# A change to a kernel

A Trainium2 kernel in raw Bass. Each change is traced through the code before it is run; then its result is given, and at the end why.

## The inputs

From the reference program:

~~~python
D_MODEL = 2048
BATCH = 1
SEQ = 256
DEPTH = 1
CTX_LEN = 256
GRID_W = 64
HEAD_DIM = 128
DA_HEADS = 8
DA_HALF = HEAD_DIM // 2
MLA_HEADS = 8
MLA_NOPE = 128
MLA_ROPE = 64
MLA_V = 128
Q_RANK = 384
KV_RANK = 256
ROPE_DIM = 64
ROPE_BASE = 10000.0
D_FF = 5632
CONV_W = 3
N_MOD = 6
EPS = 1e-6
Q_BLOCK = 128
DA_WIDTH = DA_HEADS * HEAD_DIM
MLA_WIDTH = MLA_HEADS * MLA_V
MIX_WIDTH = DA_WIDTH + MLA_WIDTH
MLA_QK = MLA_NOPE + MLA_ROPE
IN_WIDTH = 3 * DA_WIDTH + Q_RANK + KV_RANK + MLA_ROPE
DA_SCALE = 1.0 / math.sqrt(DA_HALF)
MLA_SCALE = 1.0 / math.sqrt(MLA_QK)
DEPTH_2 = 2
DN_QK_HEADS = 8
DN_V_HEADS = 16
DN_DK = 128
DN_DV = 128
DN_CONV = 4
DN_CHUNK = 64
SW_HEADS = 8
SW_PATTERNS = ((128, 1), (512, 4), (2048, 16))
SW_GROUPS = 3
SW_BLOCK = 128
ROPE_THETA = 500000.0
ROPE_DIM_2 = HEAD_DIM // 4
SC_WIDTH = 3072
SC_CONV = 3
A_Q = DN_QK_HEADS * DN_DK
A_K = DN_QK_HEADS * DN_DK
A_V = DN_V_HEADS * DN_DV
A_Z = A_V
B_Q = SW_GROUPS * SW_HEADS * HEAD_DIM
B_Z = B_V
def setup_inputs(seed=0):
    out = dict(first_inputs(seed))
    for name, value in second_inputs(seed + 1).items():
        if name != "x":
            out[name + "_2"] = value
    return out
def setup_inputs(seed=0):
    import zlib
    import numpy as np
    out = dict(_drawn_inputs(seed))
    spreads = {}
    factors = {'norm1_w': 4.827,
     'q_norm_w': 8.0,
     'kv_norm_w': 8.0,
     'lambda_q1': 4.41,
     'lambda_q2': 64.0,
     'lambda_k2': 3.883,
     'subln_w': 3.724,
     'conv_b': 8.0,
     'norm2_w': 4.902}
    for name, (base, spread) in spreads.items():
        noise = np.random.default_rng([zlib.crc32(name.encode()), seed]).standard_normal(out[name].shape)
        drawn = base * np.exp(spread * noise) if base else spread * noise
        out[name] = __import__('jax').numpy.asarray(drawn.astype(out[name].dtype))
    for name, factor in factors.items():
        out[name] = (out[name] * factor).astype(out[name].dtype)
    return out
~~~

## The kernel

This version passes the check below. Parts that the changes do not touch are left out, as marked.

~~~python
import math
from contextlib import ExitStack
import numpy as np
import concourse.bass as bass
from concourse import mybir
F32 = mybir.dt.float32
F32R = mybir.dt.float32r
ALU = mybir.AluOpType
ACT = mybir.ActivationFunctionType
AX = mybir.AxisListType.X
P = 128
SEQ = 256
TILES = SEQ // P
D = 2048
KT = D // P
CHUNK = 512
# ... lines 17 to 21 left out
HD = 128
# ... lines 23 to 32 left out
DA_SCALE = 1.0 / math.sqrt(HALF)
MLA_SCALE = 1.0 / math.sqrt(NOPE + ROPE)
LAMBDA_INIT = 0.8 - 0.6 * math.exp(-0.3 * 0)
N_MOD = 6
DN_QK, DN_V, DN_D = 8, 16, 128
DN_CHUNK = 64
SW_GROUPS, SW_HEADS = 3, 8
# ... lines 40 to 44 left out
W_BQ = SW_GROUPS * SW_HEADS * HD
W_RAW = DN_V * DN_D + W_BQ + 3 * SW_HEADS * HD
SW_SCALE = HD ** -0.5
# ... lines 48 to 69 left out
        self.engine, self.sem, self.n, self.loop_at = engine, sem, 0, None
# ... lines 71 to 73 left out
        i, first, per_turn, start = self.loop_at
# ... lines 75 to 77 left out
    def done(self, instruction):
        self.n += 1
        instruction.then_inc(self.sem, 1)
        if self.loop_at is None:
            self.engine.wait_ge(self.sem, self.n)
        else:
            i, first, per_turn, _ = self.loop_at
            self.engine.wait_ge(self.sem, (i - first) * per_turn + self.n)
class Layer:
    def __init__(self, w, chunks, groups, pieces, accs, k0=0, both=False):
        self.w, self.chunks, self.groups, self.k0, self.both = w, chunks, groups, k0, both
# ... lines 89 to 94 left out
def build_program(nc, A, out):
    with ExitStack() as ctx:
        sems = {}
        def sem(name):
            if name not in sems:
                sems[name] = ctx.enter_context(nc.semaphore(name))
            return sems[name]
# ... lines 102 to 129 left out
        X = place("X", [P, TILES, D])
# ... lines 131 to 134 left out
        ident = place("ident_sb", [P, P])
# ... lines 136 to 144 left out
        ps = ctx.enter_context(nc.psum_tensor("ps", [P, 8, CHUNK], F32))
        pos = 0
        C = {}
# ... lines 148 to 194 left out
        def load_piece(sp, L, p, kt, n_k, c_at, ncols=CHUNK, i=None, step=0):
# ... lines 196 to 202 left out
        def load_chunk(sp, L, n, c_at, ncols=CHUNK, i=None, step=0, skip=0):
# ... lines 204 to 206 left out
        def split_hi(act, L, n, g, ncols=CHUNK, i=None, step=0):
# ... lines 208 to 211 left out
            nc.scalar.activation(w_hi[s][:, 0:n_k, 0:ncols], raw[s][:, 0:n_k, 0:ncols], ACT.Copy
                                 ).then_inc(sem("hi_done"), 1)
        def split_lo(dve, L, n, g, ncols=CHUNK, i=None, step=0):
# ... lines 215 to 220 left out
        def split_chunk(split, eng, L, n, ncols=CHUNK, i=None, step=0, hooks={}, skip=0):
# ... lines 222 to 233 left out
        def matmul_chunk(pe, L, n, c, acts, ncols=CHUNK, i=None, step=0, cstep=0, hooks={}, by_tile=False):
# ... lines 235 to 279 left out
        def chunk_done(eng, L, n, i=None, step=0):
            eng.wait_ge(sem("piece_used"), at(L.p0 + (n + 1) * L.per, i, step))
        def tile_of(buf, first=0):
# ... lines 283 to 316 left out
        def ada_sp(sp):
# ... lines 318 to 320 left out
            sp.dma_start(ident[:], A["const_ident"]).then_inc(sem("cols_in"), 16)
# ... lines 322 to 360 left out
        def ada_out(dve, chain, M):
            part, c = divmod(ADA_ORDER[M], ADA_COLS)
# ... lines 363 to 367 left out
            if part == 1:
                nc.vector.tensor_tensor(scol[:], both, pair(C["b_s1"]), ALU.add).then_inc(sem("cols_out"), 1)
                dve.wait_ge(sem("cols_out"), M + 1)
                chain.done(nc.vector.scalar_tensor_tensor(m1[:, kt, :], scol[:], 1.0, pair(C["norm1_w"]), ALU.add, ALU.mult))
            else:
                nc.vector.tensor_tensor(sh1[:, kt, :], both, pair(C["b_sh1"]), ALU.add).then_inc(sem("cols_out"), 1)
                dve.wait_ge(sem("cols_out"), M + 1)
        def z_place(j):
            quarter, r = divmod(j, 4)
# ... lines 377 to 380 left out
        def z_flip(pe, j):
# ... lines 382 to 386 left out
            for k in range(2):
                c = slice((kt + k) * P, (kt + k + 1) * P)
                for t in range(TILES):
                    src, right = (ctx_in[t][:, c], diag_c[:, t, :]) if of_ctx else (X[:, t, c], diag[:, t, :])
                    last = nc.tensor.matmul(ps[:, 7, (k * TILES + t) * P:(k * TILES + t + 1) * P], src, right,
                                            start=True, stop=True)
            last.then_inc(sem("flip_t"), 1)
        def z_copy(act, j):
            act.wait_ge(sem("flip_t"), j + 1)
            nc.scalar.activation(z_tile(j).rearrange("p k s -> p (k s)"), ps[:, 7, :], ACT.Copy).then_inc(sem("z_done"), 1)
# ... lines 397 to 399 left out
        def h_form(dve, j):
# ... lines 401 to 404 left out
            for k in range(2):
                last = nc.vector.tensor_scalar(tmp_f(j)[:, k, :], z_tile(j)[:, k, :], m1[:, kt + k, int(of_ctx):int(of_ctx) + 1],
                                               sh1[:, kt + k, int(of_ctx):int(of_ctx) + 1], ALU.mult, ALU.add)
# ... lines 408 to 412 left out
        def h_high(act, j):
            act.wait_ge(sem("flip_f"), j + 1)
            nc.scalar.activation(h_split(j)[0], tmp_f(j), ACT.Copy).then_inc(sem("flip_hi"), 1)
# ... lines 416 to 507 left out
        FLIPS = {"h": KT, "lat": 7, "mix": KT // 2, "n2": KT // 2, "n3": KT // 2,
                 "mix2": MIX_KT // 2, "n4": KT // 2}
        FLIP_BANKS = {"mix": 4, "n3": 4, "mix2": 2, "n4": 4}
# ... lines 511 to 524 left out
        def square_part(act, name, src, n, t, k, group=0, junk=None):
# ... lines 526 to 531 left out
        def x_squares(act, name, L, n, tiles=range(TILES)):
# ... lines 533 to 539 left out
        def sum_parts(dve, name, s_at, squares, group=0):
            dve.wait_ge(sem("norm_ss"), squares_until(name, squares))
            nc.vector.reduce_sum(stat[:, s_at:s_at + TILES], part[:, 8 * group:8 * group + 8].rearrange("p (t n) -> p t n", t=TILES),
                                 AX).then_inc(sem("x_part"), 1)
        def root_act(act, name, k, s_at, n=TILES):
            act.wait_ge(sem("x_part"), x_part_until("n3" if name == "fn" else name, k))
            nc.scalar.activation(stat[:, s_at:s_at + n], stat[:, s_at:s_at + n], ACT.Sqrt, bias=C["eps2" if name == "n3" else "eps"],
                                 scale=1.0 / D).then_inc(sem("norm_rms"), 1)
        def root_table(act, i):
            nc.scalar.activation(stat[:, 28 + i:29 + i], C["eps"], ACT.Sqrt)
        def norm_stats_act(act, name, srcs, n_ch, s_at):
# ... lines 551 to 554 left out
            nc.scalar.activation(stat[:, s_at:s_at + len(srcs)], stat[:, s_at:s_at + len(srcs)], ACT.Sqrt,
                                 bias=C["eps"], scale=1.0 / n_ch).then_inc(sem("norm_rms"), 1)
        sq = place("sq_scratch", [P, D], at=S0)
        def sq_scratch(n):
            return sq[:, 0:n]
        def norm_diag_dve(dve, name, n, s_at, chain, diag=diag):
            wait_rms(dve, name)
            chain.done(nc.vector.reciprocal(stat[:, s_at:s_at + n], stat[:, s_at:s_at + n]))
            for t in range(n):
                last = nc.vector.tensor_scalar(diag[:, t, :], ident[:], stat[:, s_at + t:s_at + t + 1], None, ALU.mult)
# ... lines 565 to 578 stand in the diff
            for j in range(n_pairs):
                flip_pair(pe, name, src, right, j)
        def flip_hooks(pe, L, name, src, right, first_wait, ready=None, first=0):
            n_pairs = FLIPS[name]
            flipped = [first]
            def until(n):
                while flipped[0] < min(n, n_pairs):
                    if ready:
                        ready(pe, flipped[0])
                    flip_pair(pe, name, src, right, flipped[0])
# ... lines 589 to 598 left out
        def flip_dve(dve, name, n_pairs, scale, shift, hi, lo, hooks={}):
# ... lines 600 to 604 left out
            for j in range(n_pairs):
# ... lines 606 to 610 left out
                for k in range(2):
# ... lines 612 to 614 left out
                    if shift is None:
                        last = nc.vector.tensor_scalar(f, src, scale(kt), None, ALU.mult)
                    else:
                        last = nc.vector.tensor_scalar(f, src, scale(kt), shift(kt), ALU.mult, ALU.add)
# ... lines 619 to 624 left out
        def flip_hi(act, name, pairs, scale, hi):
            for j in pairs:
                act.wait_ge(sem("flip_t"), flips_before(name) + j + 1)
                for k in [slice(0, 2)] if name in ("mix", "mix2") else [slice(0, 1), slice(1, 2)]:
                    last = nc.scalar.activation(hi[:, 2 * j + k.start:2 * j + k.stop, :], flipped_pair(name, j)[:, k, :], ACT.Copy,
                                                scale=scale(2 * j + k.start))
                last.then_inc(sem("flip_hi"), 1)
        def flip_lo(dve, name, pairs, scale, hi, lo):
            for j in pairs:
                dve.wait_ge(sem("flip_hi"), flips_before(name) + j + 1)
                for k in [slice(0, 2)] if name in ("mix", "mix2") else [slice(0, 1), slice(1, 2)]:
                    kt = slice(2 * j + k.start, 2 * j + k.stop)
                    last = nc.vector.scalar_tensor_tensor(lo[:, kt, :], flipped_pair(name, j)[:, k, :], scale(kt.start),
                                                          hi[:, kt, :].bitcast(F32), ALU.mult, ALU.subtract)
                last.then_inc(sem("flip_lo"), 1)
        def flip_act(act, name, n_pairs, hi):
            for j in range(n_pairs):
                act.wait_ge(sem("flip_f"), copies_before(name) + j + 1)
                nc.scalar.activation(hi[:, 2 * j:2 * j + 2, :], tmp_f(j), ACT.Copy).then_inc(sem("flip_hi"), 1)
# ... lines 644 to 647 left out
        def c_of(name, first=0):
# ... lines 649 to 691 left out
        def late_load(sp, n):
# ... lines 693 to 696 left out
            M, r = divmod(n, UNITS)
# ... lines 698 to 722 left out
        def proj_hi(act, p):
# ... lines 724 to 732 left out
            nc.scalar.activation(w_hi[s][:, 0:n_k, 0:ncols], raw[p % RAW_PROJ][:, 0:n_k, 0:ncols], ACT.Copy
# ... lines 734 to 748 left out
        def store_act(act, j):
# ... lines 750 to 762 left out
            nc.scalar.activation(stg[0][:, :, 0:w], ps[:, proj_pair(c):proj_pair(c) + 2, 0:w], ACT.Copy
# ... lines 764 to 787 left out
        def lat_stats(act, is_q):
# ... lines 789 to 794 left out
            nc.scalar.activation(cols, cols, ACT.Sqrt, bias=C["eps"], scale=1.0 / n).then_inc(sem("lat_rms"), 1)
# ... lines 796 to 807 left out
        def lat_flip(pe, ms):
# ... lines 809 to 811 left out
            for k, m in enumerate(ms):
                for t in range(TILES):
                    last = nc.tensor.transpose(ps[:, 7, (k * TILES + t) * P:(k * TILES + t + 1) * P], lat_source(m, t)[0], ident[:])
# ... lines 815 to 829 left out
        def lat_high(act, ms):
            for m in ms:
                act.wait_ge(sem("flip_f"), LAT0 + m + 1)
                nc.scalar.activation(lat_hi[m][:], lat_f[m % 2][:], ACT.Copy).then_inc(sem("flip_hi"), 1)
# ... lines 834 to 846 left out
        def late_unit(dve, chain, n):
            M, r = divmod(n, UNITS)
# ... lines 849 to 851 left out
            for k in range(2):
# ... lines 853 to 855 left out
                elif k == 0:
                    chain.done(nc.vector.scalar_tensor_tensor(acc, w, cs, acc, ALU.mult, ALU.add))
                else:
                    nc.vector.scalar_tensor_tensor(acc, w, cs, acc, ALU.mult, ALU.add).then_inc(sem("late_used"), 1)
            dve.wait_ge(sem("late_used"), n + 1)
        def late_total(pe, M):
            pe.wait_ge(sem("late_used"), UNITS * (M + 1))
            part, c = divmod(LATE_ORDER[M], ADA_COLS)
# ... lines 864 to 871 left out
        def late_out(dve, chain, M):
            part, c = divmod(LATE_ORDER[M], ADA_COLS)
# ... lines 874 to 881 left out
            nc.vector.tensor_tensor(C[name][:, kt], ps[:, 6, 0:2 * CT:2], C["b_" + name][:, kt], ALU.add
                                    ).then_inc(sem("cols_out"), 1)
            if part == 4 and c == ADA_COLS - 1:
                dve.wait_ge(sem("cols_out"), N_ADA + M + 1)
                chain.done(nc.vector.scalar_tensor_tensor(C["m2"], C["s2"], 1.0, C["norm2_w"], ALU.add, ALU.mult))
        def gate_out(dve, which, bank):
            dve.wait_ge(sem("gate_b_in"), 16 * (which + 1))
            nc.vector.tensor_tensor(gate_rows[which][0:CT, :], ps[0:CT, bank, :], gate_bias[which][0:CT, :],
                                    ALU.add).then_inc(sem("gate_row"), 1)
# ... lines 891 to 912 left out
        def tile_list(tiles, first, k0=0):
# ... lines 914 to 990 left out
        def att_load_qk(eng, h, i=None):
# ... lines 992 to 1003 left out
            for d, s_ in zip(dsts, srcs):
                eng.dma_start(d, tok(s_)).then_inc(sem(f"at_qk_in{par}"), 16)
# ... lines 1006 to 1033 left out
        def g2_add(dve, kt, c):
# ... lines 1035 to 1042 left out
            else:
                last = nc.vector.scalar_tensor_tensor(acc, w, cs, acc, ALU.mult, ALU.add)
# ... lines 1045 to 1092 left out
        def rotate(chain, name, parts, i=None):
            for b, (x, c, s_) in enumerate(parts):
# ... lines 1095 to 1101 left out
                for h in range(2):
                    for t in range(x.shape[1]):
                        last = nc.gpsimd.tensor_tensor(m1[:, t, :, h, :], halves(x)[:, t, :, 1 - h, :],
                                                       halves(s_)[:, t, :, h, :], ALU.mult)
            chain.done(last)
            for b, (x, c, s_) in enumerate(parts):
# ... lines 1108 to 1111 left out
        def att_rope(pool, chain, h, i=None):
# ... lines 1113 to 1164 left out
        def bank(h, t):
# ... lines 1166 to 1200 left out
        def over_heads(eng, emit, chain=None, per=0):
# ... lines 1202 to 1241 left out
        def att_kT(act, h, i=None):
# ... lines 1243 to 1245 left out
            nc.scalar.activation(kT[par][:], ps[:, 5, :], ACT.Copy).then_inc(sem("at_kT"), 1)
        def att_exp(act, u, i=None):
# ... lines 1248 to 1252 left out
            for j in range(1 if latent else 2):
                last = nc.scalar.activation(ex[par][:, j, :], ps[:, bank(u // 2, par) if latent else 2 * par + j, :], ACT.Exp,
                                            bias=mx[par][:, 2 + j:3 + j], scale=MLA_SCALE if latent else DA_SCALE,
# ... lines 1256 to 1283 left out
        def sub_rms(act):
            act.wait_ge(sem("at_dve"), 3)
            nc.scalar.activation(ssum[:], ssum[:], ACT.Sqrt, bias=C["eps"], scale=1.0 / HD).then_inc(sem("act_once"), 1)
        def att_max(dve, chain, u, i=None):
# ... lines 1288 to 1295 left out
        def att_weights(dve, chain, u, i=None):
# ... lines 1297 to 1324 left out
        def lambda_dve(dve, chain):
            dve.wait_ge(sem("lam_in"), 16 * 4)
            chain.done(nc.vector.tensor_tensor(lam_in[:, 0:4:2, :], lam_in[:, 0:4:2, :], lam_in[:, 1:4:2, :], ALU.mult))
            nc.vector.reduce_sum(lamt[:, 2:4], lam_in[:, 0:4:2, :], AX).then_inc(sem("at_dve"), 1)
# ... lines 1329 to 1331 left out
        def lambda_act(act):
            act.wait_ge(sem("at_dve"), 1)
            nc.scalar.activation(lamt[:, 0:2], lamt[:, 2:4], ACT.Exp).then_inc(sem("act_once"), 1)
# ... lines 1335 to 1381 left out
        def residual(dve, chain, L, n, m, scaled=False):
# ... lines 1383 to 1395 left out
        def residual_tile(dve, chain, L, m, t, scaled=False):
# ... lines 1397 to 1424 left out
        def scale_act(act):
# ... lines 1426 to 1429 left out
            for i in range(2):
                nc.scalar.activation(fw_g[i][:], fw_g[i][:], ACT.Sqrt, bias=C["eps"]).then_inc(sem("fw_g"), 1)
# ... lines 1432 to 1446 left out
        mix = (tile_of(b_hi), tile_of(b_lo))
# ... lines 1448 to 1460 left out
        def presplit(split, eng, L, first=0, n=3, w=CHUNK):
# ... lines 1462 to 1483 left out
        for L in UP:
# ... lines 1485 to 1517 left out
        def up_conv(dve, chain, q, j, i=None):
# ... lines 1519 to 1549 left out
        def up_hi(act, q, j, i=None):
# ... lines 1551 to 1553 left out
            nc.scalar.activation(b_tiles(b_hi, j, i), ff, ACT.Copy).then_inc(sem("ff_hi"), 1)
# ... lines 1555 to 1576 left out
        def up_dve(dve, chain, q, skip, first_hooks={}):
# ... lines 1578 to 1586 left out
        def down_pe(pe, q):
# ... lines 1588 to 1595 left out
            for n in range(4):
                matmul_chunk(pe, L, n, L.c0 + n, [mix], hooks={first: own_inputs} if n == 0 else {}, by_tile=q == 1 and n == 3)
# ... lines 1598 to 1726 left out
        def cv_copy(act, s):
# ... lines 1728 to 1732 left out
            nc.scalar.activation(stg[s % 2][:], ps[:, a:a + 2, :], ACT.Copy).then_inc(freed, 1)
        def cv_flip(pe, s):
# ... lines 1735 to 1741 left out
            for k in range(CT):
                for t in range(TILES):
                    last = nc.tensor.transpose(ps[:, 4 + k // 2, (k % 2) * SEQ + t * P:(k % 2) * SEQ + (t + 1) * P],
                                               stg[s % 2][:, t, k * P:(k + 1) * P], ident[:])
            last.then_inc(sem("cv_flip"), 1)
        def causal_conv(dve, chain, weights, taps):
            src = [ps[:, 4 + k // 2, (k % 2) * SEQ:(k % 2 + 1) * SEQ] for k in range(CT)]
            for back in range(taps):
                for k in range(CT):
# ... lines 1751 to 1753 left out
                    else:
                        last = nc.vector.scalar_tensor_tensor(ff[:, k, back:SEQ], src[k][:, 0:SEQ - back], w,
                                                              ff[:, k, back:SEQ], ALU.mult, ALU.add)
# ... lines 1757 to 1770 left out
        def cv_back(pe, s):
# ... lines 1772 to 1775 left out
            for t in range(TILES):
                for k in range(CT):
                    last = nc.tensor.transpose(ps[:, 6 + t, k * P:(k + 1) * P], ff[:, k, t * P:(t + 1) * P], ident[:])
# ... lines 1779 to 1795 left out
        def raw_store(act, s):
# ... lines 1797 to 1802 left out
            nc.scalar.activation(stg[s % 2][:], ps[:, a:a + 2, :], ACT.Silu if m in GATED else ACT.Copy).then_inc(freed, 1)
            act.wait_ge(freed, count)
            act.dma_start(tok(RAW[:, m * CHUNK:(m + 1) * CHUNK]), stg[s % 2][:]).then_inc(sem(f"hy_stored{s % 2}"), 16)
        def blk_head(q, lag):
            h, odd = divmod(q - BLK_F - lag, 2)
# ... lines 1808 to 1840 left out
        def hyb_dve_at(dve, chain, s, g, steps):
# ... lines 1842 to 1864 left out
            if q == Q_END - 2:
# ... lines 1866 to 1869 left out
                for c in range(2):
                    for b in range(2):
                        last = nc.vector.memset(vn[c][b][:], 0.0)
# ... lines 1873 to 1917 left out
        def gates_act_1(act):
# ... lines 1919 to 1922 left out
            nc.scalar.activation(G["t0"][:], G["az_"][:], ACT.Exp, scale=-1.0).then_inc(sem("g_act"), 1)
            nc.scalar.activation(a_log[:], a_log[:], ACT.Exp).then_inc(sem("g_act"), 1)
            act.wait_ge(sem("g_act"), 3)
            nc.scalar.activation(G["sp"][:], G["t0"][:], ACT.Ln, bias=1.0).then_inc(sem("g_act"), 1)
        def gates_act_2(act):
            act.wait_ge(sem("g_dve"), 3)
            nc.scalar.activation(G["eg"][:], G["gc"][:], ACT.Exp).then_inc(sem("g_act"), 1)
            nc.scalar.activation(egl[:], egl[:], ACT.Exp).then_inc(sem("g_act"), 1)
            nc.scalar.activation(G["ekd"][:], G["t1"][:], ACT.Exp).then_inc(sem("g_act"), 1)
            act.wait_ge(sem("qk_ss"), 4)
            nc.scalar.activation(r_qk[:], r_qk[:], ACT.Sqrt, bias=C["eps"]).then_inc(sem("g_act"), 1)
# ... lines 1934 to 1945 left out
        def gates_flip(pe):
            pe.wait_ge(sem("g_dve"), 3)
            pe.wait_ge(sem("cv_out"), 4)
            for t in range(TILES):
                last = nc.tensor.transpose(ps[0:NH, 6, t * P:(t + 1) * P], G["gc"][:, t, :], ident[:])
# ... lines 1951 to 1956 left out
        def gates_dve_2(dve):
# ... lines 1958 to 1960 left out
            nc.vector.tensor_tensor(G["z"][:], g_in[:, :, NH:], dt, ALU.add).then_inc(sem("g_dve"), 1)
        def gates_dve_3(dve, chain):
            dve.wait_ge(sem("g_act"), 5)
            chain.done(nc.vector.scalar_tensor_tensor(G["sp"][:], G["z"][:], 0.0, G["sp"][:], ALU.max, ALU.add))
# ... lines 1965 to 2016 left out
        def blk_flip(pe, h):
# ... lines 2018 to 2020 left out
            for j in range(2):
                for t in range(TILES):
                    last = nc.tensor.transpose(ps[:, 4, (2 * j + t) * P:(2 * j + t + 1) * P], dq[h % 2][:, j, t], ident[:])
# ... lines 2024 to 2037 left out
        def blk_copy(act, h):
# ... lines 2039 to 2041 left out
            nc.scalar.activation(dqkT[h % 2][:].rearrange("p j s -> p (j s)"), ps[:, 4, :], ACT.Copy).then_inc(sem("blk_T"), 1)
        def blk_exp(act, h):
            act.wait_ge(sem("blk_diff"), h + 1)
            nc.scalar.activation(dec[:], dmax[:], ACT.Exp, scale=-1.0)
            nc.scalar.activation(decT[:], dmin[:], ACT.Exp).then_inc(sem("blk_dec"), 1)
# ... lines 2047 to 2060 left out
        def blk_masked(dve, chain, h):
# ... lines 2062 to 2066 left out
            def prod(bank):
                return ps[:, bank, 0:P].rearrange("p (t j) -> p t j", t=TILES).unsqueeze(1).to_broadcast(blk_shape)
# ... lines 2069 to 2112 left out
        q_g, k_b = ([put(f"{n}{i}", tile4) for i in range(2)] for n in ("q_g", "k_b"))
        st = [put(f"state{i}", [P, 2, DN_D]) for i in range(2)]
        vn1 = [put(f"vn1{b}", [P, 2, DN_D]) for b in range(2)]
        put = region(B0, B0 + SOLVE_BYTES)
        long_b = {(c, n): put(f"{n}0{c}", tile4) for names in (("ub", "qb", "k_d", "v_b"), ("q_gT", "wTn")) for c in range(2)
                  for n in names}
        vn = [[put(f"vn0{b}", [P, 2, DN_D]) for b in range(2)], vn1]
        w_blocks = [region(W0 + at_, W0 + at_ + PIECE_BYTES) for at_ in (0, 4 * PIECE_BYTES, PIECE_BYTES)]
        long_w = {(c, n): w_blocks[(6 * c + j) // 4](f"{n}1{c}", tile4) for c in range(2)
# ... lines 2122 to 2127 stand in the diff
        sk_in = [put(f"sw_k{i}", [P, TILES, HD]) for i in range(2)]
        put = region(W0 + 2 * PIECE_BYTES, W0 + 3 * PIECE_BYTES)
        sqkT = [put(f"sw_T{i}", [P, 2 * CHUNK]) for i in range(2)]
        put = region(W0 + 6 * PIECE_BYTES, W0 + 7 * PIECE_BYTES)
        sw_mask = put("sw_mask", [P, TILES, WQ])
        sv_in = [put(f"sw_v{i}", [P, TILES, HD]) for i in range(2)]
        put = region(W0 + 3 * PIECE_BYTES, W0 + 4 * PIECE_BYTES)
        sw_s = [put(f"sw_s{i}", [P, WQ]) for i in range(2)]
        sw_pT = [put(f"sw_pT{i}", [P, TILES, P]) for i in range(2)]
# ... lines 2137 to 2140 left out
        sw_m0 = put_s2("sw_m0", [P, TILES, SW_GROUPS + 1, RD])
        sw_m1 = put_s2("sw_m1", [P, TILES, SW_GROUPS + 1, RD])
        smx = [put_s2(f"smx{i}", [P, 8]) for i in range(2)]
        N_UNIT = 2 * SW_HEADS
        FILLS = {1: ((0, 0),), 2: ((0, 1), (1, 0)), 3: ((1, 1),)}
        def step_of(s, c):
            k, n = divmod(s, STEPS)
            return 2 * k + c, n, n // 2, n % 2, long_[k % 2]
        def rows_of(b):
            return slice(b * DN_CHUNK, (b + 1) * DN_CHUNK)
# ... lines 2151 to 2159 left out
        def blocks_load(sp, h):
            k, c = divmod(h, 2)
# ... lines 2162 to 2168 left out
                sp.wait_ge(sem("dl_o"), 2 * STEPS * (k - 1))
            for n, m in (("ub", UM), ("qb", QM)):
                for b in range(2):
                    sp.dma_start(long_[k % 2][c, n][rows_of(b), :, :, rows_of(b)],
                                 m[2 * h:2 * h + 2, :, rows_of(b), :].rearrange("v t p j -> p v t j")
                                 ).then_inc(sem(f"dl_blocks{c}"), 16)
        def sw_load_qk(sp, h):
# ... lines 2176 to 2178 left out
            for g in range(SW_GROUPS):
# ... lines 2180 to 2183 left out
        def sw_load_v(sp, h):
# ... lines 2185 to 2187 left out
            for dst, c0 in ((sv_in, D + W_BQ + SW_HEADS * HD), (z_b, W_RAW - SW_HEADS * HD)):
# ... lines 2189 to 2193 left out
        def joint_sp(sp):
# ... lines 2195 to 2201 left out
            sp.dma_start(sw_mask[:], A["const_sw_mask"]).then_inc(sem("sw_mask_in"), 16)
            sp.wait_ge(sem("piece_used"), HO.p0)
            sw_load_v(sp, 0)
            for s in range(SLOTS):
                k, n = divmod(s, STEPS)
# ... lines 2207 to 2223 left out
        def dl_scale(pool, h):
            k, c = divmod(h, 2)
# ... lines 2226 to 2234 left out
                pool.wait_ge(sem("dl_o"), 2 * STEPS * (k - 1))
# ... lines 2236 to 2239 left out
            nc.gpsimd.tensor_tensor(long_[k % 2][c, "v_b"][:], sc_v[c][:].rearrange("p t v d -> p v t d"), f("beta"), ALU.mult)
            nc.gpsimd.tensor_tensor(long_[k % 2][c, "k_d"][:], k_, f("f_kd"), ALU.mult).then_inc(sem("dl_scaled"), 1)
        def sw_rope(pool, chain, h):
# ... lines 2243 to 2247 left out
            for t in range(TILES):
                q_, k_ = sq_in[par][:, t, :, 0:RD], sk_in[par][:, t, 0:RD]
                cq = sw_c[:, t, :].unsqueeze(1).to_broadcast([P, SW_GROUPS, RD])
                nc.gpsimd.tensor_tensor(sw_m0[:, t, 0:SW_GROUPS], q_, cq, ALU.mult)
                nc.gpsimd.tensor_tensor(sw_m0[:, t, SW_GROUPS], k_, sw_c[:, t, :], ALU.mult)
                for j in range(2):
                    a, b = slice(j * f, (j + 1) * f), slice((1 - j) * f, (2 - j) * f)
                    sn = sw_n[:, t, a].unsqueeze(1).to_broadcast([P, SW_GROUPS, f])
                    nc.gpsimd.tensor_tensor(sw_m1[:, t, 0:SW_GROUPS, a], q_[:, :, b], sn, ALU.mult)
                    last = nc.gpsimd.tensor_tensor(sw_m1[:, t, SW_GROUPS, a], k_[:, b], sw_n[:, t, a], ALU.mult)
            chain.done(last)
            for t in range(TILES):
                nc.gpsimd.tensor_tensor(sq_in[par][:, t, :, 0:RD], sw_m0[:, t, 0:SW_GROUPS], sw_m1[:, t, 0:SW_GROUPS], ALU.add)
                last = nc.gpsimd.tensor_tensor(sk_in[par][:, t, 0:RD], sw_m0[:, t, SW_GROUPS], sw_m1[:, t, SW_GROUPS], ALU.add)
# ... lines 2262 to 2264 left out
            pool.wait_ge(sem("dl_out"), 2 * STEPS * (k + 1))
# ... lines 2266 to 2286 left out
        def sw_flip(pe, h, part):
# ... lines 2288 to 2290 left out
            for j in range(2):
                for t in range(TILES):
                    src = sq_in[par][:, t, 2 * part + j] if 2 * part + j < SW_GROUPS else sk_in[par][:, t]
                    last = nc.tensor.transpose(ps[:, 6, j * SEQ + t * P:j * SEQ + (t + 1) * P], src, ident[:])
            last.then_inc(sem("sw_flip"), 1)
        def dl_flip(pe, h, part):
            k, c = divmod(h, 2)
# ... lines 2298 to 2302 left out
            for v in range(2):
                for t in range(TILES):
                    o = ps[:, 6, (2 * v + t) * P:(2 * v + t + 1) * P]
                    if part == 0:
                        last = nc.tensor.transpose(o, q_g[c][:, v, t], ident[:])
                    else:
                        last = nc.tensor.matmul(o, k_b[c][:, v, t], L[c, "ub"][:, v, t], start=True, stop=True)
            last.then_inc(sem("dl_flip"), 1)
        def fills_in(s):
            k, n = divmod(s, STEPS)
# ... lines 2313 to 2324 left out
                pe.wait_ge(sem(f"{kind}_T"), sum(f[0] == kind for f in BANK_ORDER[:n]))
        def fill_pe(pe, fill):
            kind, h, part = fill
            (sw_flip if kind == "sw" else dl_flip)(pe, h, part)
        def dl_new(pe, s, c):
            h, n, t, b, L = step_of(s, c)
            if s:
                pe.wait_ge(sem("dl_state"), 2 * (s - 1) + c + 1)
            if n == 0:
# ... lines 2334 to 2350 stand in the diff
                o = ps[:, 2 + c, v * P:(v + 1) * P]
                if n:
                    nc.tensor.matmul(o, L[c, "q_gT"][:, v, t], st[c][:, v], start=True, stop=False)
                last = nc.tensor.matmul(o, L[c, "qb"][:, v, t], vn[c][b][:, v], start=n == 0, stop=True)
            last.then_inc(sem("dl_o"), 1)
        def sw_scores(pe, u):
            h, t = divmod(u, 2)
# ... lines 2358 to 2382 stand in the diff
                fill_pe(pe, fill)
            for s in (N_HYB - 2, N_HYB - 1):
                freed, count = acc_freed(s)
                pe.wait_ge(freed, count)
            for s in range(SLOTS):
                sw_fills, dl_fills = fills_in(s)
                dl_new(pe, s, 0)
                dl_new(pe, s, 1)
                dl_rest(pe, s, 0)
# ... lines 2392 to 2407 left out
            pe.wait_ge(sem("dl_out"), 2 * SLOTS)
            pe.wait_ge(sem("dl_state"), 2 * SLOTS)
        def mix2_source(kt, t):
            return o_all[:, t, kt * P:(kt + 1) * P] if kt < DN_V else y_b[:, t, (kt - DN_V) * P:(kt - DN_V + 1) * P]
        def mix2_flip(pe, j):
            mix2_ready(pe, j)
            flip_pair(pe, "mix2", mix2_source, lambda t: ident[:], j)
        def fill_act(act, fill):
# ... lines 2416 to 2419 left out
            if kind == "sw":
                if h >= 2:
                    act.wait_ge(sem("sw_sc"), 2 * (h - 1))
                nc.scalar.activation(sqkT[h % 2][:, part * CHUNK:(part + 1) * CHUNK], ps[:, 6, :], ACT.Copy).then_inc(sem("sw_T"), 1)
            else:
                k, c = divmod(h, 2)
# ... lines 2426 to 2428 left out
                    act.wait_ge(sem("dl_o"), 2 * STEPS * (k - 1))
                dst = long_[k % 2][c, "wTn" if part else "q_gT"]
                nc.scalar.activation(dst[:].rearrange("p v t s -> p (v t s)"), ps[:, 6, :], ACT.Copy, scale=-1.0 if part else 1.0
                                     ).then_inc(sem("dl_T"), 1)
        def dl_out(act, s, c):
            h, n, t, b, _ = step_of(s, c)
            act.wait_ge(sem("dl_o"), 2 * s + c + 1)
            nc.scalar.activation(o_all[rows_of(b), t, 2 * h * DN_D:2 * (h + 1) * DN_D], ps[rows_of(b), 2 + c, 0:2 * DN_D], ACT.Copy
# ... lines 2437 to 2449 stand in the diff
            raw_store(act, N_HYB - 1)
            for fill in FIRST_FILLS[2:4]:
                fill_act(act, fill)
            for s in range(SLOTS):
                sw_fills, dl_fills = fills_in(s)
                dl_out(act, s, 0)
                dl_out(act, s, 1)
                for fill in sw_fills:
                    fill_act(act, fill)
                if s:
                    sw_wT(act, s - 1)
# ... lines 2461 to 2463 left out
                    act.wait_ge(sem("dl_o"), 2 * SLOTS)
# ... lines 2465 to 2468 left out
            flip_hi(act, "mix2", (0, 1), mix2_scale, b_hi)
            sw_wT(act, N_UNIT - 1)
            presplit(split_hi, act, HO, 1, 2)
            flip_hi(act, "mix2", (2,), mix2_scale, b_hi)
# ... lines 2473 to 2475 left out
        def out_root(act, sums, heads):
            act.wait_ge(sem("out_dve"), sums)
            nc.scalar.activation(ss_a[:, :, heads], ss_a[:, :, heads], ACT.Sqrt, bias=C["eps"], scale=1.0 / DN_D).then_inc(sem("act_once"), 1)
        def dl_value(dve, s, c):
            h, n, t, b, _ = step_of(s, c)
            dve.wait_ge(sem("dl_new"), 2 * s + c + 1)
            if s >= 2:
                dve.wait_ge(sem("dl_o"), 2 * (s - 2) + c + 1)
            nc.vector.tensor_copy(vn[c][b][rows_of(b)].rearrange("p v d -> p (v d)"), ps[rows_of(b), c, 0:2 * DN_D]
                                  ).then_inc(sem("dl_vn"), 1)
        def dl_state(dve, s, c):
            h, n, t, b, _ = step_of(s, c)
            dve.wait_ge(sem("dl_o"), 2 * s + c + 1)
            if s:
                dve.wait_ge(sem("dl_state"), 2 * (s - 1) + c + 1)
            for v in range(2):
                u = ps[:, c, SEQ + v * P:SEQ + (v + 1) * P]
                if n == 0:
                    last = nc.vector.tensor_copy(st[c][:, v], u)
                else:
                    decay = egl[:, n, 2 * h + v:2 * h + v + 1]
                    last = nc.vector.scalar_tensor_tensor(st[c][:, v], st[c][:, v], decay, u, ALU.mult, ALU.add)
            last.then_inc(sem("dl_state"), 1)
        def sw_mask_max(dve, chain, u):
            par = u % 2
# ... lines 2501 to 2517 stand in the diff
            nc.vector.scalar_tensor_tensor(y_b[:, t, h * HD:(h + 1) * HD], ps[:, 7, SEQ:SEQ + HD], smx[t][:, 3:4], z_b[h % 2][:, t],
                                           ALU.mult, ALU.mult).then_inc(sem("sw_o"), 1)
        def out_sum(dve, k):
            dve.wait_ge(sem("out_pool"), 2 * k + 1)
            nc.vector.reduce_sum(ss_a[:, :, 4 * k:4 * k + 4], sq_o[:].rearrange("p t (h d) -> p t h d", d=DN_D), AX
                                 ).then_inc(sem("out_dve"), 1)
        def zero_blocks(dve, par):
            for c in range(2):
                for n in ("ub", "qb"):
                    last = nc.vector.memset(long_[par][c, n][:], 0.0)
            last.then_inc(sem("dl_zero"), 1)
        def joint_dve(dve, chain):
            for s in range(SLOTS):
                k, n = divmod(s, STEPS)
# ... lines 2532 to 2553 left out
            flip_lo(dve, "mix2", (0,), mix2_scale, b_hi, b_lo)
            sw_weights(dve, chain, N_UNIT - 1)
            flip_lo(dve, "mix2", (1,), mix2_scale, b_hi, b_lo)
            presplit(split_lo, dve, HO, 0, 1)
            flip_lo(dve, "mix2", (2,), mix2_scale, b_hi, b_lo)
# ... lines 2559 to 2579 left out
        def plain_residual_tile(dve, L, t):
            c = L.c0 + 3
            tile_done(dve, L, 3, t)
            last = nc.vector.tensor_tensor(x_cols(3, t), x_cols(3, t), ps[:, acc_pair(c) + t, :], ALU.add)
            last.then_inc(sem(f"acc_free{c % 2}" if t else "x_part"), 1)
        def plain_residual(dve, L, n):
# ... lines 2586 to 2588 left out
            nc.vector.tensor_tensor(X[:, :, cols], X[:, :, cols], ps[:, acc_pair(c):acc_pair(c) + 2, :], ALU.add
                                    ).then_inc(sem(f"acc_free{c % 2}"), 1)
        def plain_pe(pe, L, skip_wait=None):
            for n in range(4):
                matmul_chunk(pe, L, n, L.c0 + n, [mix], hooks=skip_wait if n == 0 and skip_wait else {}, by_tile=n == 3)
        def plain_sp(sp, L, skip=0):
# ... lines 2595 to 2597 left out
        def mix2_hi(act):
            return {g: (lambda pairs=pairs: flip_hi(act, "mix2", pairs, mix2_scale, b_hi)) for g, pairs in MIX2_NEXT.items()}
        def mix2_lo(dve):
            return {g: (lambda pairs=pairs: flip_lo(dve, "mix2", pairs, mix2_scale, b_hi, b_lo)) for g, pairs in MIX2_NEXT.items()}
        def plain_act(act, L, skip, norm, hooks={}):
            for n in range(4):
                own = {5: lambda: x_squares(act, norm, L, n - 1)} if n else hooks
                if L is HO and n == 1:
                    own[1] = lambda: flip_hi(act, "mix2", MIX2_LAST, mix2_scale, b_hi)
                split_chunk(split_hi, act, L, n, skip=skip if n == 0 else 0, hooks=own)
            root_table(act, 1 if norm == "n4" else 2)
        def plain_dve(dve, L, skip, hooks={}):
            for n in range(4):
                own = {3: lambda: plain_residual(dve, L, n - 1)} if n else hooks
                if L is HO and n == 1:
                    own[1] = lambda: flip_lo(dve, "mix2", MIX2_LAST, mix2_scale, b_hi, b_lo)
# ... lines 2614 to 2629 left out
        def sc_c(act, i=None):
# ... lines 2631 to 2633 left out
            nc.scalar.activation(stg[0][:], sc_acc(0), ACT.Copy).then_inc(sc_freed(0), 1)
# ... lines 2635 to 2638 left out
        def sc_b(act, i=None):
# ... lines 2640 to 2642 left out
            nc.scalar.activation(stg[1][:], sc_acc(2), ACT.Copy).then_inc(sc_freed(2), 1)
# ... lines 2644 to 2649 left out
        def sc_flip(pe, i, first=False):
# ... lines 2651 to 2653 left out
            for j in range(2):
                for k in range(CT):
                    for t in range(TILES):
                        last = nc.tensor.transpose(
                            ps[:, 4 + 2 * j + k // 2, (k % 2) * SEQ + t * P:(k % 2) * SEQ + (t + 1) * P],
                            stg[j][:, t, k * P:(k + 1) * P], ident[:])
# ... lines 2660 to 2667 left out
        def sc_hi(act, i):
            act.wait_ge(sem("sc_mul"), i)
            nc.scalar.activation(b_hi[:, bass.ds(i * CT - CT, CT), :], ff, ACT.Copy).then_inc(sem("sc_hi"), 1)
# ... lines 2671 to 2735 left out
        def last_dve(dve, chain):
            for t in range(TILES):
# ... lines 2738 to 2740 left out
                nc.vector.reduce_sum(r, part[:, 4 * t:4 * t + 4], AX).then_inc(sem("x_part"), 1)
# ... lines 2742 to 2779 left out
        def _(act):
# ... lines 2781 to 2783 left out
            for g in range(3):
                presplit(split_hi, act, WO, g, g + 1)
                if g < 2:
                    flip_hi(act, "mix", (2 * g, 2 * g + 1), mix_scale, b_hi)
# ... lines 2788 to 2819 left out
        def _(dve):
# ... lines 2821 to 2824 left out
            for g in range(3):
                presplit(split_lo, dve, WO, g, g + 1)
                if g < 2:
                    flip_lo(dve, "mix", (2 * g, 2 * g + 1), mix_scale, b_hi, b_lo)
# ... lines 2829 to 2870 left out
        def _(pe):
# ... lines 2872 to 2874 left out
            wo_pe(pe, flip_hooks(pe, WO, "mix", lambda kt, t: o_all[:, t, kt * P:(kt + 1) * P], lambda t: ident[:],
# ... lines 2876 to 2882 left out
            plain_pe(pe, HO, flip_hooks(pe, HO, "mix2", mix2_source, lambda t: ident[:], lambda: None, mix2_ready, len(MIX2_FIRST)))
# ... lines 2884 to 2915 left out
def packed(inputs):
    def columns(v):
        return np.asarray(v).reshape(-1, P).T
# ... lines 2919 to 2938 left out
~~~

## The check

Each version is built for the chip and then run in the instruction-level simulator with its race detector on. The run must end, and the outputs must be finite and agree with the reference within bounds. A version can fail by a data race, a semaphore race, a deadlock, NaN or inf, wrong values, a read of memory that it has not written, or a refusal by the build. The simulator fills memory that was never written with NaN and refuses most reads of bytes that still belong to an earlier tile.

## Change 1, to the kernel above

~~~diff
--- before.py
+++ after.py
@@ -565,14 +565,14 @@
             last.then_inc(sem("norm_diag"), 1)
         def flip_pair(pe, name, src, right, j):
             n_banks = FLIP_BANKS[name] if name in FLIP_BANKS else 2
+            flip = nc.tensor.transpose if name in ("mix", "mix2") else (lambda o, x, r: nc.tensor.matmul(o, x, r, start=True, stop=True))
             if j >= n_banks and name in FLIP_BANKS:
                 pe.wait_ge(sem("flip_lo"), flips_before(name) + j - n_banks + 1)
             elif j >= n_banks:
                 pe.wait_ge(sem("flip_f"), copies_before(name) + j - 1)
             for k in range(2):
                 for t in range(TILES):
-                    last = nc.tensor.matmul(ps[:, 4 + j % n_banks, (k * TILES + t) * P:(k * TILES + t + 1) * P],
-                                            src(2 * j + k, t), right(t), start=True, stop=True)
+                    last = flip(ps[:, 4 + j % n_banks, (k * TILES + t) * P:(k * TILES + t + 1) * P], src(2 * j + k, t), right(t))
             last.then_inc(sem("flip_t"), 1)
         def flip_pe(pe, name, src, n_pairs, right, first_wait):
             first_wait()
@@ -2122,6 +2122,8 @@
                   for j, n in enumerate(("ub", "qb", "k_d", "v_b", "q_gT", "wTn"))}
         long_ = [long_b, long_w]
         WQ = SW_GROUPS * SEQ
+        def seen_keys(t):
+            return (t + 1) * P
         RD = 32
         put = region(W0 + 5 * PIECE_BYTES, W0 + 6 * PIECE_BYTES)
         sq_in = [put(f"sw_q{i}", [P, TILES, SW_GROUPS, HD]) for i in range(2)]
@@ -2334,17 +2336,21 @@
                 pe.wait_ge(sem("dl_scaled"), h + 1)
             if n == 1:
                 pe.wait_ge(sem("dl_T"), 4 * (h // 2 + 1))
-            for v in range(2):
-                o = ps[:, c, v * P:(v + 1) * P]
-                last = nc.tensor.matmul(o, L[c, "ub"][:, v, t], L[c, "v_b"][:, v, t], start=True, stop=n == 0)
-                if n:
-                    last = nc.tensor.matmul(o, L[c, "wTn"][:, v, t], st[c][:, v], start=False, stop=True)
+            if b == 0:
+                for v in range(2):
+                    last = nc.tensor.matmul(ps[:, c, v * P:(v + 1) * P], L[c, "ub"][:, v, t], L[c, "v_b"][:, v, t], start=v == 0,
+                                            stop=True, skip_group_check=v == 1)
+            if n:
+                for v in range(2):
+                    last = nc.tensor.matmul(ps[rows_of(b), c, v * P:(v + 1) * P], L[c, "wTn"][:, v, t, rows_of(b)], st[c][:, v],
+                                            start=False, stop=True, skip_group_check=True)
             last.then_inc(sem("dl_new"), 1)
         def dl_rest(pe, s, c):
             h, n, t, b, L = step_of(s, c)
             pe.wait_ge(sem("dl_vn"), 2 * s + c + 1)
             for v in range(2):
-                nc.tensor.matmul(ps[:, c, SEQ + v * P:SEQ + (v + 1) * P], L[c, "k_d"][:, v, t], vn[c][b][:, v], start=True, stop=True)
+                nc.tensor.matmul(ps[:, c, SEQ + v * P:SEQ + (v + 1) * P], L[c, "k_d"][:, v, t], vn[c][b][:, v], start=b == 1,
+                                 stop=True, skip_group_check=b == 0)
             if s:
                 pe.wait_ge(sem("dl_out"), 2 * (s - 1) + c + 1)
             for v in range(2):
@@ -2358,25 +2364,26 @@
             pe.wait_ge(sem("sw_T"), 2 * h + 2)
             if u:
                 pe.wait_ge(sem("sw_masked"), u)
-            T = sqkT[h % 2]
+            T, w = sqkT[h % 2], seen_keys(t)
             for g in range(SW_GROUPS):
-                last = nc.tensor.matmul(ps[:, 4 + g // 2, (g % 2) * SEQ:(g % 2 + 1) * SEQ],
-                                        T[:, g * SEQ + t * P:g * SEQ + (t + 1) * P], T[:, SW_GROUPS * SEQ:], start=True, stop=True)
+                bank, first = divmod(g * w, CHUNK)
+                last = nc.tensor.matmul(ps[:, 4 + bank, first:first + w], T[:, g * SEQ + t * P:g * SEQ + (t + 1) * P],
+                                        T[:, SW_GROUPS * SEQ:SW_GROUPS * SEQ + w], start=True, stop=True)
             last.then_inc(sem("sw_sc"), 1)
         def sw_wflip(pe, u):
             pe.wait_ge(sem("sw_w"), u + 1)
             if u:
                 pe.wait_ge(sem("sw_o"), u)
-            for t in range(TILES):
-                last = nc.tensor.transpose(ps[:, 7, t * P:(t + 1) * P], sw_s[u % 2][:, t * P:(t + 1) * P], ident[:])
+            for k in range(u % 2 + 1):
+                last = nc.tensor.transpose(ps[:, 7, k * P:(k + 1) * P], sw_s[u % 2][:, k * P:(k + 1) * P], ident[:])
             last.then_inc(sem("sw_wflip"), 1)
         def sw_pv(pe, u):
             par = (u // 2) % 2
             pe.wait_ge(sem("sw_wT"), u + 1)
             pe.wait_ge(sem(f"sw_v_in{par}"), 32 * (u // 4 + 1))
-            for t in range(TILES):
-                last = nc.tensor.matmul(ps[:, 7, SEQ:SEQ + HD], sw_pT[u % 2][:, t], sv_in[par][:, t], start=t == 0,
-                                        stop=t == TILES - 1)
+            for k in range(u % 2 + 1):
+                last = nc.tensor.matmul(ps[:, 7, SEQ:SEQ + HD], sw_pT[u % 2][:, k], sv_in[par][:, k], start=k == 0,
+                                        stop=k == u % 2)
             last.then_inc(sem("sw_pv"), 1)
         def joint_pe(pe):
             for fill in FIRST_FILLS[2:4]:
@@ -2437,13 +2444,15 @@
                                  ).then_inc(sem("dl_out"), 1)
         def sw_exp(act, u):
             act.wait_ge(sem("sw_max"), u + 1)
-            nc.scalar.activation(sw_s[u % 2][:], sw_s[u % 2][:], ACT.Exp, bias=smx[u % 2][:, 1:2], scale=SW_SCALE,
+            s_ = sw_s[u % 2][:, 0:SW_GROUPS * seen_keys(u % 2)]
+            nc.scalar.activation(s_, s_, ACT.Exp, bias=smx[u % 2][:, 1:2], scale=SW_SCALE,
                                  accum_out=smx[u % 2][:, 2:3]).then_inc(sem("sw_exp"), 1)
         def sw_wT(act, u):
             act.wait_ge(sem("sw_wflip"), u + 1)
             if u >= 2:
                 act.wait_ge(sem("sw_pv"), u - 1)
-            nc.scalar.activation(sw_pT[u % 2][:].rearrange("p k q -> p (k q)"), ps[:, 7, 0:SEQ], ACT.Copy).then_inc(sem("sw_wT"), 1)
+            w = seen_keys(u % 2)
+            nc.scalar.activation(sw_pT[u % 2][:].rearrange("p k q -> p (k q)")[:, 0:w], ps[:, 7, 0:w], ACT.Copy).then_inc(sem("sw_wT"), 1)
         def joint_act(act):
             for fill in FIRST_FILLS[:2]:
                 fill_act(act, fill)
@@ -2501,17 +2510,21 @@
             dve.wait_ge(sem("sw_sc"), u + 1)
             if u >= 2:
                 dve.wait_ge(sem("sw_wflip"), u - 1)
-            nc.vector.tensor_tensor(sw_s[par][:], ps[:, 4:6, :].rearrange("p a n -> p (a n)")[:, 0:WQ], sw_mask[:, par, :], ALU.add
+            w = seen_keys(par)
+            s_ = sw_s[par][:, 0:SW_GROUPS * w]
+            nc.vector.tensor_tensor(s_.rearrange("p (g k) -> p g k", k=w),
+                                    ps[:, 4:6, :].rearrange("p a n -> p (a n)")[:, 0:SW_GROUPS * w].rearrange("p (g k) -> p g k", k=w),
+                                    sw_mask[:, par, :].rearrange("p (g k) -> p g k", k=SEQ)[:, :, 0:w], ALU.add
                                     ).then_inc(sem("sw_masked"), 1)
             dve.wait_ge(sem("sw_masked"), u + 1)
-            chain.done(nc.vector.reduce_max(smx[par][:, 0:1], sw_s[par][:], AX))
+            chain.done(nc.vector.reduce_max(smx[par][:, 0:1], s_, AX))
             nc.vector.tensor_scalar(smx[par][:, 1:2], smx[par][:, 0:1], -SW_SCALE, None, ALU.mult).then_inc(sem("sw_max"), 1)
         def sw_weights(dve, chain, u):
-            s_ = sw_s[u % 2]
+            s_, w = sw_s[u % 2], seen_keys(u % 2)
             dve.wait_ge(sem("sw_exp"), u + 1)
             nc.vector.reciprocal(smx[u % 2][:, 3:4], smx[u % 2][:, 2:3])
-            chain.done(nc.vector.tensor_tensor(s_[:, 0:SEQ], s_[:, 0:SEQ], s_[:, SEQ:2 * SEQ], ALU.add))
-            nc.vector.tensor_tensor(s_[:, 0:SEQ], s_[:, 0:SEQ], s_[:, 2 * SEQ:3 * SEQ], ALU.add).then_inc(sem("sw_w"), 1)
+            chain.done(nc.vector.tensor_tensor(s_[:, 0:w], s_[:, 0:w], s_[:, w:2 * w], ALU.add))
+            nc.vector.tensor_tensor(s_[:, 0:w], s_[:, 0:w], s_[:, 2 * w:3 * w], ALU.add).then_inc(sem("sw_w"), 1)
         def sw_out(dve, u):
             h, t = divmod(u, 2)
             dve.wait_ge(sem("sw_pv"), u + 1)
~~~

### Trace

1. The diff by hunk.
 - `flip_pair`: names "mix" and "mix2" use `nc.tensor.transpose`, the rest `matmul`; banks 4 and up, semaphore `flip_t`.
 - `seen_keys(t)`: 128 or 256.
 - `dl_new`: the `ub`·`v_b` product only at `b == 0`; `wTn` product on 64 rows; banks 0 and 1, columns 0 to 255; semaphore `dl_new`.
 - `dl_rest`: the `k_d` product takes `start=b == 1`; columns 256 to 511.
 - `sw_scores`: key width `w`, packed over banks 4 and 5.
 - `sw_wflip`, `sw_pv`: loops of `u % 2 + 1` trips, bank 7.
 - `sw_exp`, `sw_wT`, `sw_mask_max`, `sw_weights`: narrowed to `w` or 3`w` columns of `sw_s`, `sw_pT`.

2. `flip_pair`. The "mix" and "mix2" callers printed (`wo_pe(... lambda t: ident[:]`, `plain_pe(pe, HO, ...)`, `mix2_flip`) all pass `ident[:]` as `right`. Does the argument order hold? `flip(o, x, r)` maps to `transpose(out, in_, identity)`, and the result `in.T @ identity` is the same product as before. The output slice is 128 fp32 columns in one bank, and `last.then_inc(sem("flip_t"), 1)` stays. A diagonal scale would be lost under a transpose, but no diagonal reaches these names. The dtype lines of `o_all` and `y_b` are left out; other fp32 transposes into `ps` with `ident[:]` are printed, and nothing shown gives these two another dtype.

3. `dl_new`, first trip s=0, c=0: n=0, t=0, b=0. v=0 writes `ps[:, 0, 0:128]` with `start=True`; v=1 writes columns 128 to 255 with `start=False`. Does v=1 add to stale data? The Trainium skill's page "PSUM — Partial Sum Buffer" states that a starting matmul clears the bits of the whole 2 KiB bank on every quadrant written; all four are written. Bits of columns 128 to 255 are therefore clear and v=1 overwrites. With n=0 no `wTn` follows, and `last` is set.

4. `dl_rest`, s=0: columns 256 to 511, `start=False`. Their bits were cleared by step 3's start and `dl_new` wrote only columns 0 to 255, so both v overwrite. Leftovers of the hybrid phase in banks 0 and 1 cannot be added.

5. Second trip s=1: n=1, t=0, b=1. No `ub` matmul runs. `wTn` writes `ps[64:128, 0, v*128:...]` with `start=False`. Are rows 64 to 127 still holding the `ub`·`v_b` product of the same t? At s=0 all 128 rows were written for t=0. Since then bank 0 received only the `k_d` product on columns 256 to 511, without start, so bits of columns 0 to 255 stay set and the data stays. The add gives ub·v_b + wTn·st on rows 64 to 127, what the old full-height version left there. Is `ub` for both blocks present at n=0? `blocks_load` loads both b values, and `v_b` is formed whole by `dl_scale`; the `dl_scaled` wait for h stands at n=0.

6. Still s=1: `dl_value` reads `ps[rows_of(1), 0, 0:256]`, then `dl_rest` with b=1 uses `start=True` twice. The first clears bits, not data; the second clears the first's bits. Is anything accumulated afterwards on those columns? The next write to them is at s=2 after a fresh start in `dl_new`. It closes.

7. Middle trip s=2: n=2, t=1, b=0. The start on v=0 clears bits, v=1 overwrites, then `wTn` on rows 0 to 63 adds for both v, since both column ranges are set in quadrants 0 and 1. The order of v loops matters: both `ub` matmuls precede both adds, so the start of v=0 cannot erase an add. Rows 64 to 127 stay pure `ub`·`v_b` for s=3. At s=4 (n=0 of the next head pair) b=0 starts again. The last slot is n=3, b=1, as in step 5.

8. Operands: output start partition 64 with 64 stationary columns `L[c, "wTn"][:, v, t, rows_of(b)]`. The Trainium skill's TensorE page takes column tiles from output starts 0, 32, 64 or 96, so 0 and 64 are legal; K is 128. The layout is `"p v t s"` in `fill_act`, so the last index selects output rows. First `wTn` read is at n=1, behind the `dl_T` wait.

9. Ordering on banks 0 and 1. Can PE write while VectorE reads? `dl_new` at s still waits `dl_state` ≥ 2(s−1)+c+1, which covers the reads of columns 256 to 511; `dl_rest` waits `dl_vn` ≥ 2s+c+1, covering `dl_value`. `dl_new` increments once per call: for b=1, n is 1 or 3, so `last` is bound. The same PSUM page lets MATMULs complete in program order, so one increment on the last suffices. Each new `start=False` write carries `skip_group_check`, and all of them stop.

10. `sw_scores`. t=0, w=128: g=0,1,2 give bank 4 at 0, 128, 256. t=1, w=256: (4,0), (4,256), (5,0). No output crosses a bank. Keys are `T[:, 768:768+w]`, inside 1024 columns. u=2h+t, so `u % 2` equals t in every other function.

11. `sw_mask_max`: output [128,3,w] on `sw_s[:, 0:3w]`, input the first 3w columns of banks 4 and 5, mask `[:, :, 0:w]` of width-256 groups. Shapes agree. For t=0 the read is 384 columns, exactly those written. Are dropped keys truly masked? Keys 128 to 255 lie after every query of tile 0; the mask's contents are left out, and a sliding window over past positions makes them masked with weight zero. This is an assumption the name supports rather than a printed line.

12. `sw_exp` works on 3w columns and sums them; `sw_weights` folds w, 2w, 3w in place; all were written by the mask add. For u even `sw_wflip` transposes one 128-column block, `sw_wT` copies 128 columns, and `sw_pv` does k=0 with start and stop. `sw_pT[0]`'s second half is never written, nor read. For u odd both blocks run as before. Waits and increment counts per u are unchanged, so reuse of `sw_s` by `sw_wflip` ≥ u−1 and of `sw_pT` by `sw_pv` ≥ u−1 holds.

13. Weighing: no fault follows. The riskiest access is the b=1 `wTn` add onto rows 64 to 127, left from the previous step; it is closed by `start=b == 1` on `k_d`, which keeps the bits set in between. What remains open is the unseen mask and unseen dtypes. The forecast is that the version passes.

Verdict before the run: it passes the check (chance of passing: 88 in 100).

### Result

The version passed the check.

## Why change 1 passed

A near version failed with a data race:

~~~text
PsumBankConflict: PSUM bank conflict (core 0): Activation READ(ps) and the earlier DVE READ(ps) both use PSUM bank 2, partitions 0-31, and nothing orders them: the earlier instruction is DVE instruction #1463 and engine Activation is only synchronized with DVE instructions through #1456.
Prior Instruction I-7703 : DVE TensorCopy out=[dt.float32@state0_205_set+128:[[256, 128], [1, 128]]] in=[dt.float32@ps_set+1408:[[4096, 128], [1, 128]]]  update:S[dl_state]++1
Current Instruction I-4093 : ACT Activation wait:S[dl_o]>=1 out=[dt.float32@o_all_137_set:[[4096, 64], [1, 256]]] in=[dt.float32@ps_set+1024:[[4096, 64], [1, 256]], 0, 1, 0] func=ActivationFunctionType.Copy  update:S[dl_out]++1
~~~

From that version to this one:

~~~diff
--- before.py
+++ after.py
@@ -2350,5 +2350,6 @@
             pe.wait_ge(sem("dl_vn"), 2 * s + c + 1)
             for v in range(2):
-                nc.tensor.matmul(ps[:, 2 + c, SEQ + v * P:SEQ + (v + 1) * P], L[c, "k_d"][:, v, t], vn[c][b][:, v], start=True, stop=True)
+                nc.tensor.matmul(ps[:, c, SEQ + v * P:SEQ + (v + 1) * P], L[c, "k_d"][:, v, t], vn[c][b][:, v], start=b == 1,
+                                 stop=True, skip_group_check=b == 0)
             if s:
                 pe.wait_ge(sem("dl_out"), 2 * (s - 1) + c + 1)
@@ -2498,5 +2499,5 @@
                 dve.wait_ge(sem("dl_state"), 2 * (s - 1) + c + 1)
             for v in range(2):
-                u = ps[:, 2 + c, SEQ + v * P:SEQ + (v + 1) * P]
+                u = ps[:, c, SEQ + v * P:SEQ + (v + 1) * P]
                 if n == 0:
                     last = nc.vector.tensor_copy(st[c][:, v], u)
~~~

The place most likely to break was bank `c`, which holds both products: `dl_new` fills columns 0 to 255 and `k_d` columns 256 to 511. `start=b == 1` keeps the bits set between b=0 and b=1, so `wTn` with `start=False` adds onto the saved rows 64 to 127. At b=1 the start clears the bits of the b=0 `k_d` result, so it is overwritten. The Trainium skill's PSUM page gives this bit rule.

The near version wrote `k_d` to `ps[:, 2 + c, SEQ + v * P:...]`, and `dl_state` read it there. In its message the DVE copy reads `ps_set+1408`, which is bank 2, column 384 (v=1). The Activation reads `ps_set+1024`, bank 2 from column 0, as `dl_out` does. Both wait only on `dl_o`, and nothing orders them against each other. The deciding rule comes from the message: two engines may not use one bank and the same partitions unordered. The PSUM page agrees, reads against reads included.

Here `dl_state` reads `ps[:, c, SEQ + v * P:...]` and `dl_out` reads bank `2 + c`, so the two readers use different banks. The kernel before the change already had this placement, and change 1 keeps it on the `k_d` line it edits.

The trace in hindsight. Steps 3 to 7 decided the accumulation risk: the `start=False` add onto rows 64 to 127 and the start flags of `k_d` were followed through bits and data. Step 9 asks "Can PE write while VectorE reads?" and settles that pair, but no step tests `dl_out` on Activation against `dl_state` on DVE, the pair that failed in the near version; the separate banks close it. Step 11 rests on the unseen mask contents, step 2 partly on unseen dtypes, step 5 partly on left-out waits. The simulator pass settles these for the check; a chip run of either version is not run.

To carry over. When a matmul result moves to, or shares, a PSUM bank, list the engines that read each bank and find the wait between every two of them, even if both only read. Then follow the start flags through the bits of the other columns of that bank.
